# A change to a kernel

A Trainium2 kernel in raw Bass. Each change is traced through the code before it is run; then its result is given, and at the end why.

## The inputs

From the reference program:

~~~python
D_MODEL = 1024
BATCH = 1
SEQ = 256
DEPTH = 2
GRID_W = 64
CTX_LEN = 256
N_MOD = 6
EPS = 1e-6
D_CONV = D_MODEL // 2
CONV_WIDTH = 31
D_POOL = D_MODEL // 2
POOL_WINDOWS = (2, 4, 8, 16)
POOL_GROUP = D_POOL // len(POOL_WINDOWS)
EVEN_IN = 2 * D_CONV + D_POOL
EVEN_MIX = D_CONV + D_POOL
MLA_HEADS = 4
Q_LORA = D_MODEL // 4
KV_LORA = D_MODEL // 8
QK_NOPE = 128
QK_ROPE = 64
V_HEAD = 128
DIFF_HEADS = 4
DIFF_QK = 64
DIFF_V = 128
DIFF_QK_COLS = DIFF_HEADS * 2 * DIFF_QK
Q_COLS = Q_LORA + DIFF_QK_COLS
KV_COLS = KV_LORA + QK_ROPE + DIFF_QK_COLS + DIFF_HEADS * DIFF_V
ODD_IN = Q_COLS + KV_COLS
ODD_MIX = MLA_HEADS * V_HEAD + DIFF_HEADS * DIFF_V
MLA_SCALE = (QK_NOPE + QK_ROPE) ** -0.5
DIFF_SCALE = DIFF_QK ** -0.5
ROPE_BASE = 10000.0
Q_BLOCK = 128
N_EXPERTS = 32
N_GROUPS = 8
EXPERTS_PER_GROUP = N_EXPERTS // N_GROUPS
TOP_K = 2
D_EXPERT = 256
N_EVEN = (DEPTH + 1) // 2
N_ODD = DEPTH // 2
kernel_name = "hybrid_conv_pool_mla_diffattn_moe_dit"
~~~

The reference program's inputs, by name, type and shape:

~~~text
x: float32 [1, 256, 1024]
c: float32 [1, 1024]
ctx: float32 [1, 256, 1024]
c_ctx: float32 [1024]
mod_w: float32 [2, 1024, 6144]
mod_b: float32 [2, 6144]
norm_g: float32 [2, 2, 1024]
even_w_in: float32 [1, 1024, 1536]
conv_dw_w: float32 [1, 31, 512]
conv_dw_b: float32 [1, 512]
conv_ln_g: float32 [1, 512]
conv_ln_b: float32 [1, 512]
pool_w: float32 [1, 4, 128, 128]
pool_scale: float32 [1, 512]
even_w_out: float32 [1, 1024, 1024]
odd_w_in: float32 [1, 1024, 1984]
mla_g_cq: float32 [1, 256]
mla_w_uq: float32 [1, 256, 768]
mla_g_ckv: float32 [1, 128]
mla_w_ukv: float32 [1, 128, 1024]
qk_g_mla: float32 [1, 2, 192]
qk_g_diff: float32 [1, 2, 64]
diff_lambda: float32 [1, 4, 64]
diff_sub_g: float32 [1, 128]
odd_w_out: float32 [1, 1024, 1024]
router_w: float32 [1024, 32]
router_b: float32 [32]
moe_w_gate: float32 [2, 32, 1024, 256]
moe_w_up: float32 [2, 32, 1024, 256]
moe_w_down: float32 [2, 32, 256, 1024]
~~~

## The kernel

This version passes the check below. Parts that the changes do not touch are left out, as marked.

~~~python
from contextlib import ExitStack
import math
import numpy as np
import concourse.bass as bass
from concourse import mybir
P = 128
D = 1024
KC = D // P
NT = 4
HALF = 256
TOK = 512
N_MOD = 6
# ... lines 13 to 21 left out
ST = 64
# ... lines 23 to 49 left out
def constants():
# ... lines 51 to 73 left out
    row, col = (t // 64).astype(np.float32), (t % 64).astype(np.float32)
# ... lines 75 to 81 left out
R_TAPS = 128
# ... lines 83 to 104 left out
    for kind in OIN:
# ... lines 106 to 139 left out
        at = free.pop(0)
# ... lines 141 to 151 left out
def generator_kernel(nc, a, out):
    STREAM = stream_plan()
    where = {u: n for n, u in enumerate(STREAM)}
    PLACES = slot_plan(STREAM)
    with ExitStack() as ctx:
# ... lines 157 to 159 left out
        def sem(name):
            if name not in sems:
                sems[name] = ctx.enter_context(nc.semaphore(name))
            return sems[name]
# ... lines 164 to 167 left out
        csg = sb("csg", [P, 16])
        mods = sb("mods", [P, 2, N_MOD, KC, 2])
        gsc = sb("gsc", [P, 2, 2, KC, 2])
        rw = sb("rw", [P, KC, EXPERTS])
        X = sb("X", [P, NT, D])
# ... lines 173 to 175 left out
        GB = sb("GB", [P, 2, D])
        pw = GB[:, :, :].rearrange("p a d -> p (a d)")[:, 1088:1600].rearrange("p (g d) -> p g d", g=4)
        MR = sb("MR", [P, 2, 512])
        rows = MR[:, 0, 0:384].rearrange("p (b d) -> p b d", b=3)
        WORK = sb("WORK", [P, 8576])
# ... lines 181 to 186 stand in the diff
            s, e = CONST[name]
            return cst[:, s + lo:(e if hi is None else s + hi)]
        ident = C("ident")
        used = [0]
        def cut(n):
            used[0] += n
            return small[:, used[0] - n:used[0]]
        ss = cut(4)
        rstd = cut(4)
        XS = {"a": B[:, :].rearrange("p (i d) -> p i d", i=NT), "m": WORK[:, 0:4096].rearrange("p (i d) -> p i d", i=NT)}
# ... lines 197 to 261 left out
        PBANK = (0, 1, 4, 5)
# ... lines 263 to 279 left out
        ROW_GATES = [GB[:, 1, 0:512], GB[:, 1, 512:1024], MR[:, 0, :], MR[:, 1, :]]
# ... lines 281 to 289 left out
        last_tok = csg[:, 0:2]
        SPREAD = [(t, h) for t in range(NT) for h in (0, 1)]
# ... lines 292 to 294 left out
        PP = wk[:, 2288:2288 + 2176].rearrange("p (g s t) -> p g s t", g=4, s=2)
        CV = wk[:, 4464:4464 + 2048].rearrange("p (m t) -> p m t", m=4)
        ACC = [wk[:, 6512 + 512 * i:7024 + 512 * i] for i in (0, 1)]
        SGL = [wk[:, 7536 + 512 * i:8048 + 512 * i] for i in (0, 1)]
# ... lines 299 to 306 stand in the diff
                self.eng, self.s, self.n = eng, sem(name), 0
            def __call__(self, ins):
                self.n += 1
                ins.then_inc(self.s, 1)
# ... lines 311 to 314 left out
        SUMS = [[MR[:, h, :] for h in (0, 1)], [B[:, 2048 + 512 * h:2560 + 512 * h] for h in (0, 1)],
                [B[:, 3072 + 512 * h:3584 + 512 * h] for h in (0, 1)], [wk[:, 512 * h:512 * h + 512] for h in (0, 1)]]
        SUM_STEPS = {6: 2, 7: 1, 8: 3, 9: 1, 11: 9, 13: 9, 14: 5}
        def freed(n):
# ... lines 319 to 323 left out
            if u[0] == "win":
                return ("glu_mm", 4 * u[1] + 4) if u[1] < 2 else ("pool_mm", 4)
            if u[0] == "wout":
                return "out_mm", 8 * u[1] + (u[2] + 1) * (4, 2)[u[1]]
            if u[0] == "oin":
                return "proj_mm", 1 + max(i for i, it in enumerate(ITEMS) if it[0] == u[1])
# ... lines 330 to 353 left out
        ssq = cut(16)
        rs = cut(16)
        ssr = cut(4)
        mx = cut(4)
        nb = cut(4)
        es = cut(4)
        ri = cut(16)
        oss = cut(2)
# ... lines 362 to 368 stand in the diff
        def count(i, kinds):
            return sum(it[0] in kinds for it in ITEMS[:i])
        OUT_BANKS = ((4, 5, 6), (0, 1))
        NORMED = ("kd", "ckv", "ql", "qd", "qm", "kvm")
        BLOCKS = {"kd": 4, "qd": 4, "ckv": 1, "ql": 2, "qm": 3, "kvm": 3}
        def project_pe(pe, loaded, sum_columns):
            def source(i):
# ... lines 376 to 380 left out
                dst = bank[PBANK[i % 4]]
                if kind in OIN:
# ... lines 383 to 387 left out
                    for k in range(KC):
                        mm = pe.matmul(dst[:, 0:hi - lo], hT[:, k, t * P:(t + 1) * P], w[:, k, :], start=k == 0, stop=k == KC - 1)
                else:
                    n = where[("lora",)]
                    lora = pieces(n)[0]
                    if kind == "kvm" and t == 0 and p == 0:
                        loaded(pe, n)
                        pe.wait_ge(sem("cols"), sum(it[0] in ("ckv", "ql") for it in ITEMS))
                    if kind == "qm":
                        for k in range(2):
                            mm = pe.matmul(dst[:, 0:384], cqT[:, k, (t - 2) * P:(t - 1) * P],
                                           lora[:, 768 * k + 384 * p:768 * k + 384 * p + 384], start=k == 0, stop=k == 1)
                    else:
                        mm = pe.matmul(dst[:, :], ckvT[:, t * P:(t + 1) * P], lora[:, 1536 + 512 * p:2048 + 512 * p],
                                       start=True, stop=True)
                mm.then_inc(sem("proj_mm"), 1)
            def turn(i):
# ... lines 405 to 408 left out
                if c >= 2:
                    pe.wait_ge(sem("cols"), c - 1)
# ... lines 411 to 428 left out
        def attention_pe(pe, sum_rows):
            pe.wait_ge(sem("cols"), count(99, NORMED))
# ... lines 431 to 473 left out
            def turn_o(i):
# ... lines 475 to 477 left out
                pe.transpose(bank[6][:, 0:P], OR[i % 2], ident).then_inc(sem("o_turned"), 1)
# ... lines 479 to 490 left out
        def attention_scalar(act, gate_rows):
            def cols(i):
# ... lines 493 to 515 left out
                ins.then_inc(sem("cols"), 1)
# ... lines 517 to 550 left out
            def o_cols(i):
# ... lines 552 to 556 left out
                else:
                    act.wait_ge(sem("pv_mm"), i + 1)
                    act.activation(to, bank[VBANK[i % 2]][:, 0:P], ACT.Copy).then_inc(sem("o_cols"), 1)
# ... lines 560 to 566 left out
            def turned_probs(i):
# ... lines 568 to 570 left out
                act.activation(PT[i % 2], bank[4][:, :], ACT.Copy).then_inc(sem("pt_done"), 1)
# ... lines 572 to 582 left out
            gate_rows("a1", (1,), (2, 3))
        def moe_scalar(act, L, gate_rows, hcols, experts):
            nt, c, over, ntile = moe_plan(L)
            score = routing(L)["score"]
            if L == 0:
                act.wait_ge(sem("logit_parts"), 2)
                act.activation(MR[:, 0, 0:HALF], bank[0][:, 0:HALF], ACT.Copy).then_inc(sem("logit_rows"), 1)
            act.wait_ge(sem("logit_parts"), (3, 5)[L])
            act.activation(MR[:, 0, nt * P - HALF:nt * P], bank[1][:, 0:HALF], ACT.Copy).then_inc(sem("logit_rows"), 1)
# ... lines 592 to 594 left out
            act.wait_ge(sem("raw_scaled"), L + 1)
            act.activation(score[:, 32 * (nt - 2):32 * nt], score[:, 32 * (nt - 2):32 * nt], ACT.Sigmoid).then_inc(sem("scored"), 1)
            H2 = h2_order(nt)
            def h_rows(part):
                for n in part:
                    t, h = H2[n]
                    act.wait_ge(sem("h2_turned"), 8 * L + n + 1)
                    act.activation(B[:, 1024 * t + 512 * h:1024 * t + 512 * h + 512], bank[2 * (n % 2)][:, :], ACT.Copy).then_inc(sem("h2_rows"), 1)
            if L == 0:
                hcols("m0", 1, range(4), LAST_BANKS)
# ... lines 605 to 613 stand in the diff
                    act.activation(hw[:, 2048:3072].rearrange("p (s k j) -> p k s j", s=2, k=KC)[:, 4 * h:4 * h + 4],
                                   bank[7 - 7 * h][:, :].rearrange("p (k s j) -> p k s j", k=4, s=2), ACT.Copy).then_inc(sem("first_cols"), 1)
                else:
                    for k in range(4):
                        ins = act.activation(HG[1][0][:, 4 * h + k, :], bank[7 - 7 * h][:, ST * k:ST * k + ST], ACT.Identity,
                                             bias=mods[:, 1, 3, 4 * h + k, 1:2], scale=gsc[:, 1, 1, 4 * h + k, 1:2])
                    ins.then_inc(sem("first_cols"), 1)
            if L == 0:
                gate_rows(0, (3, 4))
# ... lines 623 to 645 left out
        def overflow_scalar(act, L):
            n = overflow_count(act, L)
            with act.If(n > 0):
                with act.Fori(0, n) as j:
                    for q in range(2):
# ... lines 651 to 653 left out
                        act.activation(HET[0].rearrange("p f s -> p (f s)"), bank[3][:, 0:DE], ACT.Copy).then_inc(sem(f"over_het{L}"), 1)
# ... lines 655 to 698 left out
        def overflow_vector(dve, L):
            c = moe_plan(L)[1]
            n = overflow_count(dve, L)
            with dve.If(n > 0):
# ... lines 703 to 705 left out
                with dve.Fori(0, n) as j:
# ... lines 707 to 709 left out
                    if L == 0:
                        g0, gd, s0, sd = ROW_GATES
                        mk = msk[:, bass.ds(j + 8 * c, 1)]
                        dve.scalar_tensor_tensor(out=OXS, in0=gd, scalar=mk, in1=g0, op0=ALU.mult, op1=ALU.add).then_inc(sem("over_t10"), 1)
# ... lines 714 to 724 left out
                    else:
                        dve.tensor_tensor(by_half(HG[1][0]), turned_halves(), by_half(gsc[:, 1, 1, :, 1:2].to_broadcast([P, KC, ST])), ALU.mult).then_inc(sem("over_t11"), 1)
                        dve.wait_ge(sem("over_t11"), 4 * j + 1)
                        dve.tensor_tensor(HG[1][0], HG[1][0], mods[:, 1, 3, :, 1:2].to_broadcast([P, KC, ST]), ALU.add).then_inc(sem("over_hg1"), 1)
# ... lines 729 to 748 left out
        def take_old(pool, L, dst, i):
            rows_ = moe_plan(L)[0] * P
            return pool.indirect_dma_start(dst, None, xa.rearrange(HALVES, h=2), bass.IndirectOffsetOnAxis(ap=smalli[:, i:i + 1], axis=0),
                                           bounds_check=2 * rows_ - 1, oob_is_err=False)
        def put_new(pool, L, src, i):
            rows_ = moe_plan(L)[0] * P
            dst = (xa, out[0])[L].rearrange(HALVES, h=2)
            return pool.indirect_dma_start(dst, bass.IndirectOffsetOnAxis(ap=smalli[:, i:i + 1], axis=0), src, None,
# ... lines 757 to 781 left out
                    pool.wait_ge(sem(f"over_stored{L}"), 16 * j + 16)
            with pool.Else():
                pool.nop()
            pool.nop()
# ... lines 786 to 792 stand in the diff
        LAST_BANKS = (4, 6, 7, 1)
        shifted = MR[:, 1, 256:256 + EXPERTS]
        shift_rows = MR[0:2, 1, 288:288 + EXPERTS]
        rws = MR[:, 1, 0:KC * EXPERTS].rearrange("p (k e) -> p k e", k=KC)
        RAWT = [B[:, 2048 + 1024 * j:3072 + 1024 * j] for j in (0, 1)]
        def x_tiles(tag):
            return (2, 3) if tag == "m1" else (0, 1, 2, 3)
        def norm_of(tag):
            return int(tag[1]), int(tag[0] == "m"), 3 * int(tag[0] == "m")
        def stream_cols(tag):
            return [(1, 0, 256)] if tag == "m1" else [(0, 0, 256), (1, 256, 512)]
        @block.sync
        def _(sp):
            def load(n, pairs):
# ... lines 807 to 831 left out
                if STREAM[n][0] == "gu" and STREAM[n][2] >= EXPERTS - 2:
                    (dst, src), = pairs
                    sp.dma_start(dst[:, 0:2048], src[:, 0:2048]).then_inc(sem(f"weights_in{at}"), 16)
                    if STREAM[n][2] == EXPERTS - 1:
                        for i in (n - 1, n):
                            (dst, src), = expert_sources(STREAM[i][1], STREAM[i][2], i, "gu")
                            sp.dma_start(dst[:, 2048:4096], src[:, 2048:4096]).then_inc(sem("last_halves"), 16)
                    return
                if STREAM[n][0] == "down" and STREAM[n][2] == STEPS - 1:
                    (dst, src), = pairs
                    sp.dma_start(dst[:, 0:2048], src[:, 0:2048]).then_inc(sem(f"weights_in{at}"), 16)
                    sp.dma_start(dst[:, 2048:4096], src[:, 2048:4096]).then_inc(sem("last_down"), 16)
                    return
                for dst, src in pairs:
                    sp.dma_start(dst, src).then_inc(sem(f"weights_in{at}"), 16)
            def save_rows(L):
                sp.wait_ge(sem("x_added"), (8, 20)[L])
                for j, t in enumerate(x_tiles(f"m{L}")):
                    sp.dma_start(xa[j * P:(j + 1) * P, :], X[:, t, :]).then_inc(sem("x_saved"), 16)
            sp.dma_start(rows[96:128, 0, :], a["norm_g"].rearrange("i n (c p) -> (i n c) p", p=P)).then_inc(sem("rows_in"), 16)
            sp.dma_start(rows[0:96, 0, :], a["mod_b"].rearrange("i (v p) -> (i v) p", p=P)).then_inc(sem("rows_in"), 16)
            sp.dma_start(rows[0:124, 1, :], a["conv_dw_w"][0].rearrange("t (c p) -> (t c) p", p=P)).then_inc(sem("rows_in"), 16)
# ... lines 854 to 867 left out
        def _(pe):
            pe.wait_ge(sem("rows_in"), 16 * 14)
# ... lines 870 to 872 left out
            pe.transpose(bank[7][:, 256:294], rows[0:NROWS3, 2, :], ident[0:NROWS3, 0:NROWS3]).then_inc(sem("par_turned"), 1)
# ... lines 874 to 910 left out
            def sum_rows():
                pe.wait_ge(sem("sum_done"), 4 * TAPS + 2 * KC)
                pe.wait_ge(sem("exp_done"), len(UNITS))
                for h in range(2):
                    pe.matmul(bank[2 + h][:, :], C("ones").to_broadcast([P, P]), SUMS[0][h], start=True, stop=True).then_inc(sem("gate_mms"), 1)
            def sum_moe_rows():
                pe.wait_ge(sem("sum_done"), 4 * TAPS + 8 * KC)
                pe.wait_ge(sem("gate_rows"), gates_before("a1") + 1)
                for h in range(2):
                    mm = pe.matmul(bank[2][ST * h:ST * h + ST, :], C("ones").to_broadcast([P, ST]), SUMS[3][h], start=True, stop=True)
                mm.then_inc(sem("gate_mms"), 1)
# ... lines 922 to 945 left out
            def turn_raw(L, j):
                pe.wait_ge(sem("x_added"), (7, 19)[L] + j)
                for h in range(2):
                    if j == 1 and h == 1:
                        pe.wait_ge(sem("logit_rows"), (1, 4)[L])
                    for k in range(4):
                        mm = pe.transpose(bank[RAW_BANKS[j][h]][:, k * P:(k + 1) * P], X[:, 2 + j, 512 * h + k * P:512 * h + (k + 1) * P], ident)
                    mm.then_inc(sem("raw_turned"), 1)
            def shift_row(L):
                for k in range(KC):
                    mm = pe.matmul(bank[7][0:2, 0:EXPERTS], mods[:, L, 3, k, :], rw[:, k, :], start=k == 0, stop=k == KC - 1)
                mm.then_inc(sem("logit_parts"), 1)
            def turn_last(tag, ks):
                at = 4 * (tag == "m0")
                pe.wait_ge(sem("xs"), 4 * nth(tag) + 2 + at // 2)
                for k in ks:
                    if k >= 4:
                        pe.wait_ge(sem("ht_0"), ht_before(tag, 0) + at + k - 3)
                    for j in range(2):
                        mm = pe.transpose(bank[LAST_BANKS[k % 4]][:, j * P:(j + 1) * P], XS["m"][:, 2 + j, k * P:(k + 1) * P], ident)
                    mm.then_inc(sem("turned"), 1)
            def gates(tag, L, v, streams, banks):
                n = 0
                for s in streams:
                    for h in range(2):
                        for c in range(4):
                            mm = pe.matmul(bank[banks[n]][:, c * P:(c + 1) * P],
                                           mods[:, L, v, 4 * h + c, s:s + 1].to_broadcast([P, P]), ident, start=True, stop=True)
                        mm.then_inc(sem("gate_mms"), 1)
                        n += 1
            def moe_gates(banks):
                for n, col in enumerate((mods[:, 0, 5, :, 0:1], gdiff.unsqueeze(2))):
                    for c in range(4):
                        for h in range(2):
                            k = 4 * h + c
# ... lines 981 to 995 stand in the diff
                    w = slot(n)
                    loaded(pe, n)
                    for j, t in enumerate(tiles):
# ... lines 999 to 1006 left out
            def route(L):
# ... lines 1008 to 1012 left out
                def turn_logits(n, b, tiles):
                    pe.wait_ge(sem("logit_rows"), n)
                    for j, t in enumerate(tiles):
                        mm = pe.matmul(bank[b][:, j * 32:j * 32 + 32], MR[:, 0, t * P:(t + 1) * P], C("sel32"), start=True, stop=True)
                    mm.then_inc(sem("logits"), 1)
                if L == 0:
                    for i in range(2):
                        pe.wait_ge(sem(f"ht_{i}"), ht_before("m0", i) + 4)
# ... lines 1021 to 1023 left out
                pe.matmul(bank[4][:, 0:EXPERTS], ident[0:2, 1:2].to_broadcast([2, P]), shift_rows, start=True, stop=True)
# ... lines 1025 to 1031 left out
                def h_rows(part):
                    for n in part:
# ... lines 1034 to 1040 left out
                        for k in range(4):
                            mm = pe.transpose(bank[2 * (n % 2)][:, k * P:(k + 1) * P], hT[:, 4 * h + k, t * P:(t + 1) * P], ident)
                        mm.then_inc(sem("h2_turned"), 1)
                if L == 0:
                    turn_last("m0", range(4))
                    h_rows(range(2))
                    turn_last("m0", range(4, KC))
# ... lines 1048 to 1051 left out
                pe.matmul(bank[5][:, 0:n8], C("lower"), G[:, 0:n8], start=True, stop=False)
                for s in range(nt):
                    mm = pe.matmul(bank[5][:, 8 * s + 8:n8].rearrange("p (b g) -> p b g", g=8), C("ones").to_broadcast([P, P]),
                                   G[:, 8 * s:8 * s + 8].unsqueeze(1).to_broadcast([P, nt - s, 8]), start=False, stop=s == nt - 1)
# ... lines 1056 to 1062 stand in the diff
                for h in range(2):
                    if L == 0:
                        pe.wait_ge(sem("h2_rows"), 6 + 2 * h)
                    for k in range(4):
# ... lines 1067 to 1080 left out
            def experts(L):
                c = moe_plan(L)[1]
                G0, U0 = GROUPS * L, STEPS * L
                def turn_rows(g, s):
# ... lines 1085 to 1094 left out
                    for i in range(4):
                        mm = pe.transpose(bank[0][:, i * P:(i + 1) * P], XSG[L][s][:, i * P:(i + 1) * P], ident)
                    mm.then_inc(sem(f"hg_turned_{s}"), 1)
                def gate_up(u, s, middle=None):
# ... lines 1099 to 1110 left out
                    dst = bank[7] if s else bank[1 + u % 2]
# ... lines 1112 to 1121 left out
                def turn_hidden(u, s):
                    if u == 0 and s == 0:
                        pe.wait_ge(sem("gate_rows"), gates_before(f"m{L}") + (2, 1)[L])
# ... lines 1125 to 1208 left out
            def pool_rows(g):
# ... lines 1210 to 1216 left out
                mm.then_inc(sem("pool_mm"), 1)
# ... lines 1218 to 1238 left out
            gates("a0", 0, 2, (0, 1), (0, 1, 2, 3))
# ... lines 1240 to 1242 left out
            for g in range(4):
                pe.wait_ge(sem("pooled"), g + 1)
                pe.matmul(bank[4 + g][:, :], pw[:, g, :], mixT[:, g, :], start=True, stop=True).then_inc(sem("pool_mm"), 1)
            def out_half(i, ks):
                h, j = divmod(i, NT)
# ... lines 1248 to 1257 left out
            pe.wait_ge(sem("gate_rows"), 4)
            for t in range(NT):
                for m in range(4):
                    mm = pe.transpose(bank[t][:, m * P:(m + 1) * P], CV[:, m, t * P:(t + 1) * P], ident)
# ... lines 1262 to 1265 left out
            for m in range(4):
                for t in range(NT):
                    mm = pe.transpose(bank[m][:, t * P:(t + 1) * P], LNS[:, t, m * P:(m + 1) * P], ident)
                mm.then_inc(sem("ln_turned"), 1)
            mod_turn(6)
            for i in range(8):
# ... lines 1272 to 1282 stand in the diff
            turn_pair("m0", 0, range(4, KC))
            turn_raw(0, 0)
            turn_raw(0, 1)
            for i in range(2):
                pe.wait_ge(sem(f"ht_{i}"), ht_before("m0", i) + 4)
# ... lines 1288 to 1291 left out
            turn_pair("a1", 0, range(4))
            mod(7)
            turn_pair("a1", 0, range(4, KC))
            turn_pair("a1", 1, range(KC))
            for i in range(2):
                pe.wait_ge(sem(f"ht_{i}"), ht_before("a1", i) + 8)
# ... lines 1298 to 1309 left out
        def _(act):
            r1 = "(o p) -> o p"
            for r, n, src in ((R_CCTX, 8, a["c_ctx"].rearrange(r1, p=P)), (R_C, 8, a["c"][0].rearrange(r1, p=P)),
# ... lines 1313 to 1316 left out
                act.dma_start(rows[r - 256:r - 256 + n, 2, :], src).then_inc(sem("rows_in"), 16)
            act.wait_ge(sem("par_ready"), 1)
            act.activation(csg[:, :], par[:, R_CCTX:R_CCTX + 16], ACT.Sigmoid).then_inc(sem("sig_done"), 1)
            def square_rows(tag, order):
                if tag == "a0":
                    act.wait_ge(sem("x_in"), 64)
                for j in order:
                    t = x_tiles(tag)[j]
                    if tag[0] == "m":
                        act.wait_ge(sem("x_added"), 16 * norm_of(tag)[0] + len(x_tiles(tag)) + j + 1)
                    if tag == "a1":
                        act.wait_ge(sem("x_added"), 8 + 2 * t + 2)
                    act.activation(XS[tag[0]][:, t, :], X[:, t, :], ACT.Square,
                                   accum_out=ss[:, t:t + 1]).then_inc(sem("ss"), 1)
            def mod_copy(i):
                act.wait_ge(sem("mod_mm"), i + 1)
                act.activation(MR[:, i % 2, :], bank[MOD_BANK[i]][:, :], ACT.Copy).then_inc(sem("mod_rows"), 1)
# ... lines 1334 to 1340 left out
            def hcols(tag, i, ks=range(0, KC, 2), banks=(0, 1, 2, 3)):
                L, n, v = norm_of(tag)
                act.wait_ge(sem("gsc"), 2 * L + n + 1)
                s, lo, hi = stream_cols(tag)[i]
                for k in ks:
                    u = KC * i + k
                    act.wait_ge(sem("turned"), 16 * nth(tag) + u + 1)
                    if tag == "m0" and u == 6:
                        act.wait_ge(sem("x_added"), 7)
                    act.activation(hT[:, k, lo:hi], bank[banks[u % 4]][:, 0:HALF], ACT.Identity,
                                   bias=mods[:, L, v, k, s:s + 1], scale=gsc[:, L, n, k, s:s + 1]).then_inc(sem("ht_0"), 1)
            def shift_row(L):
                act.wait_ge(sem("logit_parts"), (1, 4)[L])
                act.activation(shift_rows, bank[7][0:2, 0:EXPERTS], ACT.Copy).then_inc(sem("logit_rows"), 1)
            def raw_cols(L, j, h):
                act.wait_ge(sem("raw_turned"), 4 * L + 2 * j + h + 1)
                act.activation(RAWT[j][:, 512 * h:512 * h + 512], bank[RAW_BANKS[j][h]][:, :], ACT.Copy).then_inc(sem("raw_cols_0"), 1)
            def gate_rows(tag, streams, banks):
                n = 0
                for s in streams:
                    for h in range(2):
                        act.wait_ge(sem("gate_mms"), gates_before(tag) + n + 1)
                        act.activation(GB[:, s, 512 * h:512 * h + 512], bank[banks[n]][:, :], ACT.Copy)\
                           .then_inc(sem("gate_rows"), 1)
                        n += 1
            def moe_gate_rows(L, banks):
                for n, b in enumerate(banks):
                    act.wait_ge(sem("gate_mms"), gates_before(f"m{L}") + n + 1)
                    act.activation(GM[n], bank[b][:, :], ACT.Copy).then_inc(sem("gate_rows"), 1)
            def experts(L):
# ... lines 1371 to 1376 left out
                def hidden_cols(u, s):
                    act.wait_ge(sem(f"he_turned_{s}"), U0 + u + 1)
                    act.activation(HET[s].rearrange("p f s -> p (f s)"), bank[3 + s][:, 0:DE], ACT.Copy).then_inc(sem(f"het_{s}"), 1)
# ... lines 1380 to 1414 left out
            for u in range(0, 2 * KC, 2):
                i, k = divmod(u, KC)
                act.wait_ge(sem("turned"), u + 1)
                act.activation(hT[:, k, 256 * i:256 * i + 256], bank[u % 4][:, 0:HALF], ACT.Copy).then_inc(sem("ht_0"), 1)
            mod_copy(1)
            act.wait_ge(sem("gsc"), 1)
            act.wait_ge(sem("ht_0"), 8)
            for k in range(0, KC, 2):
                for s, lo, hi in stream_cols("a0"):
                    act.activation(hT[:, k, lo:hi], hT[:, k, lo:hi], ACT.Identity,
                                   bias=mods[:, 0, 0, k, s:s + 1], scale=gsc[:, 0, 0, k, s:s + 1]).then_inc(sem("ht_0"), 1)
# ... lines 1426 to 1430 left out
            def pool_in(g):
                act.wait_ge(sem("pool_mm"), g + 1)
                act.activation(PP[:, g, :, PADP:PADP + HALF], bank[4 + g % 2][:, :].rearrange("p (s t) -> p s t", s=2), ACT.Copy)\
# ... lines 1434 to 1442 left out
            act.wait_ge(sem("pads"), 2)
# ... lines 1444 to 1452 left out
            for g in range(4):
                act.wait_ge(sem("pool_mm"), 4 + g + 1)
                act.activation(mixT[:, 4 + g, :], bank[4 + g][:, :], ACT.Identity, scale=par[:, R_PSC + g:R_PSC + g + 1])\
                   .then_inc(sem("pool_out"), 1)
            gate_rows("a0", (0, 1), (0, 1, 2, 3))
            mod_copy(6)
            for m in range(4):
                act.wait_ge(sem("ln_turned"), NT + m + 1)
                if m >= 2:
                    act.wait_ge(sem("mix_done"), m - 1)
# ... lines 1463 to 1468 stand in the diff
            hcols("m0", 0, (4, 6))
            raw_cols(0, 0, 0)
            raw_cols(0, 0, 1)
            raw_cols(0, 1, 0)
            square_rows("m0", (3,))
            moe_scalar(act, 0, moe_gate_rows, hcols, experts)
            square_rows("a1", range(4))
            mod_copy(7)
            hcols("a1", 0)
            hcols("a1", 1)
            attention_scalar(act, gate_rows)
            moe_gate_rows(1, (2,))
            square_rows("m1", (0,))
# ... lines 1482 to 1486 left out
            square_rows("m1", (1,))
            moe_scalar(act, 1, moe_gate_rows, hcols, experts)
        def attention_vector(dve, link, mod_sum, sum_columns):
            tt, ts, red = dve.tensor_tensor, dve.tensor_scalar, dve.tensor_reduce
            la = brow[:, B_LAM:B_LAM + 256].rearrange("p (a b d) -> p a b d", a=2, b=2)
            dve.wait_ge(sem("brow_in"), 64)
            dve.wait_ge(sem("ht_1"), ht_before("a1", 1) + 8)
# ... lines 1494 to 1496 left out
            def rope(rows_, n, t, out_):
                r4 = rows_.rearrange("p (n a d) -> p n a d", n=n, a=2)
                cosb = C("cos", 32 * (t - 2), 32 * (t - 1)).unsqueeze(1).to_broadcast([P, 2 * n, 32])
                sinb = C("sin", 32 * (t - 2), 32 * (t - 1)).unsqueeze(1).to_broadcast([P, 2 * n, 32])
# ... lines 1501 to 1507 left out
                tt(o4[:, :, 0, :], c4[:, :, 0, :], s4[:, :, 1, :], ALU.subtract)
# ... lines 1509 to 1523 left out
            def rows_of(i):
# ... lines 1525 to 1538 left out
                if kind == "kvm":
                    two = src[:, :].rearrange("p (h d) -> p h d", h=2)[:, :, 0:P]
                    tt(qn[:, 0:256].rearrange("p (h d) -> p h d", h=2), two, rb_, ALU.mult).then_inc(sem("item_dve"), 1)
                    tt(rt.rearrange("p (h d) -> p h d", h=2), KR[:, t, :].unsqueeze(1).to_broadcast([P, 2, 64]),
                       r.unsqueeze(2).to_broadcast([P, 2, 64]), ALU.mult).then_inc(sem("rows_done"), 1)
# ... lines 1544 to 1623 left out
        def _(dve):
# ... lines 1625 to 1628 left out
            dve.memset(YP[:, :, :, PADC + HALF:], 0.0).then_inc(sem("pads"), 1)
            dve.memset(PP[:, :, :, 0:PADP], 0.0)
            dve.memset(PP[:, :, :, PADP + HALF:], 0.0).then_inc(sem("pads"), 1)
            dve.wait_ge(sem("pads"), 2)
# ... lines 1633 to 1637 left out
            tt(cs[:, :, 0:2].rearrange("p k s -> p s k"), csg.rearrange("p (s k) -> p s k", s=2),
               par[:, R_CCTX:R_CCTX + 16].rearrange("p (s k) -> p s k", s=2), ALU.mult).then_inc(sem("par_ready"), 1)
            def mod_columns(i):
                L, v = MOD_PAIRS[i]
                r = R_MODB + 48 * L + 8 * v
                dve.wait_ge(sem("mod_turned"), i + 1)
                tt(mods[:, L, v, :, :].rearrange("p (h c) s -> p h c s", h=2), bank[7][:, 0:16].rearrange("p (c h s) -> p h c s", c=4, h=2),
                   par[:, r:r + 8].rearrange("p (h c) -> p h c", h=2).unsqueeze(3).to_broadcast([P, 2, 4, 2]), ALU.add).then_inc(sem("mod_cols"), 1)
            def mod_sum(n):
# ... lines 1647 to 1653 stand in the diff
                    dve.wait_ge(sem("sum_done"), 4 * TAPS + n - 1)
                w, c, acc = columns(unit, 1024 * (k % 4) + 512 * h, 512), cs[:, k, 1:2], SUMS[j][h]
                if k == 0 and j in (1, 2):
                    ins = ts(acc, w, c, None, ALU.mult)
# ... lines 1658 to 1660 left out
            def sum_columns(j, n):
                r = R_MODB + 48 + 8 * (j + 2)
                dve.wait_ge(sem("mod_turned"), 7 + j + n)
                tt(mods[:, 1, j + 2:j + 2 + n, :, :].rearrange("p v k s -> p (v k) s"),
                   bank[7][:, 16 * j:16 * (j + n)].rearrange("p (k s) -> p k s", s=2),
                   par[:, r:r + 8 * n].unsqueeze(2).to_broadcast([P, 8 * n, 2]), ALU.add).then_inc(sem("mod_cols"), 1)
            def norm_scale(L, n):
                dve.wait_ge(sem("mod_cols"), (2, 5, 8, 9)[2 * L + n])
                g = par[:, R_NORM + 16 * L + 8 * n:R_NORM + 16 * L + 8 * n + 8]
                for s in range(2):
                    ins = dve.scalar_tensor_tensor(out=gsc[:, L, n, :, s], in0=mods[:, L, 3 * n + 1, :, s], scalar=1.0, in1=g, op0=ALU.add, op1=ALU.mult)
                ins.then_inc(sem("gsc"), 1)
# ... lines 1673 to 1676 left out
            def norm_rows(tag):
                L, n, v = norm_of(tag)
                if tag == "a1":
# ... lines 1680 to 1685 left out
            def hcols(tag, i, ks):
                L, n, v = norm_of(tag)
                dve.wait_ge(sem("gsc"), 2 * L + n + 1)
                s, lo, hi = stream_cols(tag)[i]
                for k in ks:
                    u = KC * i + k
                    dve.wait_ge(sem("turned"), 16 * nth(tag) + u + 1)
                    ts(hT[:, k, lo:hi], bank[u % 4][:, 0:HALF], gsc[:, L, n, k, s:s + 1], mods[:, L, v, k, s:s + 1],
                       ALU.mult, ALU.add).then_inc(sem("ht_1"), 1)
            def raw_weights(L):
                dve.wait_ge(sem("gsc"), 2 * L + 2)
                dve.wait_ge(sem("pool_w_in"), 32)
                dve.wait_ge(sem("gate_mms"), gates_before(f"a{L}") + (4, 2)[L])
                tt(rws, rw[:, :, :], gsc[:, L, 1, :, 1:2].to_broadcast([P, KC, EXPERTS]), ALU.mult)
            def raw_logits(L):
# ... lines 1701 to 1709 left out
                else:
                    dve.wait_ge(sem("rstd"), 4 * nth("m1") + 2)
# ... lines 1712 to 1716 left out
                ins.then_inc(sem("raw_scaled"), 1)
            def add_out(L, streams):
                nj = 2 * len(streams)
                dve.wait_ge(sem("gate_rows"), gates_before(f"a{L}") + 2 * len(streams))
                for h in range(2):
                    for j in range(nj):
                        i = h * nj + j
                        last = i == 2 * nj - 1
                        if i >= 2:
                            dve.wait_ge(sem("x_added"), 16 * L + i - 1 + last)
# ... lines 1727 to 1731 left out
                        if last:
                            x = X[:, NT - 1, 512:1024]
                            dve.wait_ge(sem("out_used"), 8 * L + i + 1)
                            tt(x, x, OUTT[L][i % 2], ALU.add).then_inc(sem("x_added"), 1)
# ... lines 1736 to 1739 left out
            def route(L):
                nt, c, over, ntile = moe_plan(L)
                r = routing(L)
                dve.wait_ge(sem("brow_in"), 64)
# ... lines 1744 to 1749 left out
                m1, m2, m3 = (r["m12"][:, nt * 8 * i:nt * 8 * i + nt * 8] for i in range(3))
# ... lines 1751 to 1834 left out
                tt(brhs[:, 0:nv * nt * ntile].rearrange("p (t v n) -> p t v n", t=nt, v=nv), mask.unsqueeze(2).to_broadcast([P, nt, nv, ntile]),
                   vals.unsqueeze(3).to_broadcast([P, nt, nv, ntile]), ALU.mult).then_inc(sem("onehot"), 1)
# ... lines 1837 to 1854 left out
            def experts(L):
                c = moe_plan(L)[1]
                G0, U0 = GROUPS * L, STEPS * L
                def rows_in(g):
                    name, before = ROWS_IN[g % 3]
                    dve.wait_ge(sem(name), (32 * (g // 3) + 32, before + 16 * (g // 3) + 16)[L])
                def scaled_rows(g, s):
# ... lines 1862 to 1868 left out
                    g0, gd, s0, sd = ROW_GATES
# ... lines 1870 to 1873 left out
                def group_cols(g, s):
                    dve.wait_ge(sem(f"hg_turned_{s}"), turned_by(L, g))
                    if L == 1:
                        link(tt(by_half(HG[1][0]), turned_halves(), by_half(gsc[:, 1, 1, :, 1:2].to_broadcast([P, KC, ST])), ALU.mult))
                        tt(HG[1][0], HG[1][0], mods[:, 1, 3, :, 1:2].to_broadcast([P, KC, ST]), ALU.add).then_inc(sem("hg_0"), 1)
# ... lines 1879 to 1888 left out
                def out_rows(g, s):
# ... lines 1890 to 1901 left out
                    rows_in(g)
                    dve.tensor_tensor(YO[s], YO[s], XR[L][g % 3][s], ALU.add).then_inc(sem(f"y_rows_{s}"), 1)
                def last_places():
                    for i in range(2):
                        dve.wait_ge(sem(f"hg_turned_{i}"), GROUPS - 1)
                    for i in range(2):
                        for t in range(NT):
                            ins = ts(LAST_HOT[i][:, t * P:t * P + P], C("iota128"), last_tok[:, i:i + 1], float(NOROW - t * P), ALU.subtract, ALU.is_equal)
# ... lines 1910 to 1912 left out
                        out_rows(g, 1)
                    with dve.Else():
                        bump(dve, [("vector_chain", 1), ("y_used_1", 1)] + [("y_rows_1", 1)] * (g < GROUPS - 1))
                    dve.nop()
# ... lines 1917 to 1922 stand in the diff
                    hidden(u, 0)
                    if q == 0 and g:
                        out_rows(g - 1, 0)
                        if c == 2:
# ... lines 1927 to 1952 left out
            for j in range(4):
                scaled("a0", j)
# ... lines 1955 to 1961 left out
            dve.wait_ge(sem("gsc"), 1)
            dve.wait_ge(sem("ht_1"), 8)
            for k in range(1, KC, 2):
                for s, lo, hi in stream_cols("a0"):
                    ts(hT[:, k, lo:hi], hT[:, k, lo:hi], gsc[:, 0, 0, k, s:s + 1], mods[:, 0, 0, k, s:s + 1],
                       ALU.mult, ALU.add).then_inc(sem("ht_1"), 1)
            for m in range(4):
# ... lines 1969 to 1973 left out
                for j in range(TAPS):
                    col = R_TAPS + 4 * j + m
                    src, w, acc = YP[:, m, :, j:j + HALF], par[:, col:col + 1], s3(ACC[j % 2])
# ... lines 1977 to 1988 left out
            for t in range(NT):
                dve.wait_ge(sem("ln_turned"), t + 1)
                link(dve.bn_stats(stats[:, 6 * t:6 * t + 6], bank[t][:, :]))
                dve.bn_aggr(mv[:, 2 * t:2 * t + 2], stats[:, 6 * t:6 * t + 6]).then_inc(sem("ln_stats"), 1)
            dve.wait_ge(sem("ln_rstd"), 1)
            for t in range(NT):
                ts(LNS[:, t, :], bank[t][:, :], mv[:, 2 * t:2 * t + 1], lrs[:, t:t + 1], ALU.subtract, ALU.mult).then_inc(sem("ln_rows"), 1)
            dve.wait_ge(sem("mod_cols"), 6)
            tt(gdiff, mods[:, 0, 5, :, 1], mods[:, 0, 5, :, 0], ALU.subtract)
            for m in range(4):
                dve.wait_ge(sem("sig_done"), m + 6)
                tt(mixT[:, m, :], mixT[:, m, :], SGL[m % 2], ALU.mult).then_inc(sem("mix_done"), 1)
# ... lines 2001 to 2008 stand in the diff
            raw_logits(0)
            route(0)
            experts(0)
            overflow_vector(dve, 0)
            for n, (t, h) in enumerate(SPREAD):
                dve.wait_ge(sem("ln_turned"), 2 * NT + n + 1)
                dve.wait_ge(sem(("x_in", "x_back")[t // 2]), (96, 32)[t // 2])
                x = X[:, t, 512 * h:512 * h + 512]
                tt(x, x, bank[SPREAD_BANKS[n]][:, :], ALU.add).then_inc(sem("x_added"), 1)
            norm_rows("a1")
# ... lines 2019 to 2027 left out
        def _(pool):
            link = Chain(pool, "pool_chain")
            pool.dma_start(cst[:, :], a["const"][:, 0:NCONST - 4 * HALF]).then_inc(sem("const_in"), 16)
            def power(dst, src, n, scale, name):
                link(pool.tensor_scalar(dst, src, scale, EPS, ALU.mult, ALU.add))
                pool.tensor_tensor(dst, dst, C("half", 0, 1).to_broadcast([P, n]), ALU.pow).then_inc(sem(name), 1)
# ... lines 2034 to 2040 left out
            def add_out(L, tiles):
                for h in range(2):
                    for j, t in enumerate(tiles):
                        i = h * len(tiles) + j
                        if i < 2 * len(tiles) - 1:
                            pool.wait_ge(sem("out_used"), 8 * L + i + 1)
                            x = X[:, t, 512 * h:512 * h + 512]
                            pool.tensor_tensor(x, x, OUTT[L][i % 2], ALU.add).then_inc(sem("x_added"), 1)
                        if h == 1:
# ... lines 2050 to 2055 stand in the diff
                        pool.wait_ge(sem(f"y_rows_{s}"), (GROUPS - 1) * L + g + 1)
                        put_new(pool, L, YO[s], 48 + g * c + s).then_inc(sem(f"y_stored_{s}"), 16)
                def take_group(g):
                    for s in range(c):
# ... lines 2060 to 2075 left out
            rstd_of("a0")
# ... lines 2077 to 2081 left out
            for at, src in ((B_RB, a["router_b"]), (B_QKM, a["qk_g_mla"][0].rearrange("a d -> (a d)")),
                            (B_QKD, a["qk_g_diff"][0].rearrange("a d -> (a d)")), (B_LAM, a["diff_lambda"][0].rearrange("a d -> (a d)"))):
                n = src.shape[0]
                pool.dma_start(brow[:, at:at + n], src.partition_broadcast(P)).then_inc(sem("brow_in"), 16)
            pool.wait_ge(sem("const_in"), 32)
            for g, w in enumerate(WINDOWS):
# ... lines 2088 to 2091 left out
                while k < w:
                    width -= k
                    dst = TA if src is not TA else TB
                    link(pool.tensor_tensor(dst[:, :, 0:width], src[:, :, 0:width], src[:, :, k:k + width], ALU.add))
                    src, k = dst, 2 * k
                dst = TA if src is not TA else TB
# ... lines 2098 to 2100 left out
                pool.tensor_tensor(s3, dst[:, :, 0:HALF], PP[:, g, :, PADP:PADP + HALF], ALU.subtract).then_inc(sem("pooled"), 1)
            pool.wait_ge(sem("ln_stats"), NT)
# ... lines 2103 to 2109 left out
            pool.dma_start(MR[0:1, :, :].rearrange("p a d -> p (a d)"), a["mod_b"][1:2, 2 * D:3 * D]).then_inc(sem("brow_in"), 16)
# ... lines 2111 to 2121 left out
            pool.dma_start(wk[0:1, 0:1024], a["mod_b"][1:2, 5 * D:6 * D]).then_inc(sem("brow_in"), 16)
# ... lines 2123 to 2131 left out
def packed(inputs):
    def cols(w, pieces):
# ... lines 2134 to 2164 left out
~~~

## The check

Each version is built for the chip and then run in the instruction-level simulator with its race detector on. The run must end, and the outputs must be finite and agree with the reference within bounds. A version can fail by a data race, a semaphore race, a deadlock, NaN or inf, wrong values, a read of memory that it has not written, or a refusal by the build. The simulator fills memory that was never written with NaN and refuses most reads of bytes that still belong to an earlier tile.

## Change 1, to the kernel above

~~~diff
--- before.py
+++ after.py
@@ -181,6 +181,7 @@
         small = sb("small", [P, 860])
         smalli = sb("smalli", [P, 72], U32)
         bank = [ctx.enter_context(nc.psum_tensor(f"bank{i}", [P, 512], F32)) for i in range(8)]
+        gd = nc.dram_tensor("gate_rows", (32, P), F32, kind="Internal").ap()
         xa = nc.dram_tensor("x_rows", (TOK, D), F32, kind="Internal").ap()
         HALVES = "t (h c) -> (t h) c"
         def C(name, lo=0, hi=None):
@@ -299,8 +300,9 @@
         TA = GB[:, 0, 0:544].rearrange("p (s t) -> p s t", s=2)
         TB = GB[:, :, :].rearrange("p a d -> p (a d)")[:, 544:1088].rearrange("p (s t) -> p s t", s=2)
         LNS = hT[:, 0:4, :]
-        stats = cut(24)
-        mv = cut(8)
+        gate_cols = cut(32)
+        stats, mv = gate_cols[:, 0:24], gate_cols[:, 24:32]
+        gate_parts = MR[0:32, 1, 384:512]
         lrs = cut(4)
         class Chain:
             def __init__(self, eng, name):
@@ -362,7 +364,6 @@
         ors = cut(2)
         lam = cut(8)
         gdiff = cut(8)
-        gsc_diff, shift_diff = csg[:, 8:16], mv
         subs = cut(1)
         lamp = OR[0]
         OUTT = [[hw[:, 3072:3584], MR[:, 0, :]], [wk[:, 1024:1536], wk[:, 1536:2048]]]
@@ -605,9 +606,6 @@
                 h_rows(range(2))
                 hcols("m0", 1, range(4, KC), LAST_BANKS)
                 h_rows(range(2, 8))
-                for n, b in enumerate((1, 3, 4, 6)):
-                    act.wait_ge(sem("gate_mms"), gates_before("r0") + n + 1)
-                    act.activation(ROW_GATES[n], bank[b][:, :], ACT.Copy).then_inc(sem("gate_rows"), 1)
             for h in range(2):
                 act.wait_ge(sem("first_mm"), 2 * L + h + 1)
                 if c == 2:
@@ -786,7 +784,7 @@
         def nth(tag):
             return ("a0", "m0", "a1", "m1").index(tag)
         def gates_before(tag):
-            return {"a0": 0, "r0": 4, "m0": 8, "a1": 10, "m1": 12}[tag]
+            return {"a0": 0, "m0": 4, "a1": 6, "m1": 8}[tag]
         def ht_before(tag, i):
             return {"a0": (0, 0), "m0": (16, 16), "a1": (28, 20), "m1": (36, 28)}[tag][i]
         RAW_BANKS = ((4, 6), (5, 7))
@@ -981,15 +979,6 @@
                             mm = pe.matmul(bank[banks[n]][ST * h:ST * h + ST, c * P:(c + 1) * P], col[:, k, :].to_broadcast([P, ST]), ident,
                                            start=True, stop=True)
                     mm.then_inc(sem("gate_mms"), 1)
-            def row_gates(banks):
-                cols = (gsc[:, 0, 1, :, 0:1], gsc_diff.unsqueeze(2), mods[:, 0, 3, :, 0:1], shift_diff.unsqueeze(2))
-                for n, col in enumerate(cols):
-                    for c in range(4):
-                        for h in range(2):
-                            k = 4 * h + c
-                            mm = pe.matmul(bank[banks[n]][ST * h:ST * h + ST, c * P:(c + 1) * P], col[:, k, :].to_broadcast([P, ST]), ident,
-                                           start=True, stop=True)
-                    mm.then_inc(sem("gate_mms"), 1)
             def project_out(L, lhs, tiles):
                 for h in range(2):
                     n = where[("wout", L, h)]
@@ -1056,7 +1045,6 @@
                 mm.then_inc(sem("ranks"), 1)
                 if L == 0:
                     h_rows(range(4, 8))
-                    row_gates((1, 3, 4, 6))
                 pe.wait_ge(sem("first_hot"), L + 1)
                 pe.wait_ge(sem("mod_cols"), (7, 9)[L])
                 w = ST * c
@@ -1272,11 +1260,15 @@
                 if i >= 3:
                     pe.wait_ge(sem("out_used"), i - 2)
                     out_half(i, range(4))
+                if i == 4:
+                    pe.wait_ge(sem("ln_stats"), NT + 1)
+                    pe.transpose(bank[7][0:32, P:2 * P], gate_cols, ident).then_inc(sem("pool_mm"), 1)
                 for k in range(4, KC):
                     if i == 0:
                         pe.wait_ge(sem("mix_done"), k - 3)
                     if i == 7 and k == 6:
                         turn_pair("m0", 0, range(4))
+                        pe.wait_ge(sem("pads"), 3)
                         shift_row(0)
                     mm = out_half(i, (k,))
                 mm.then_inc(sem("out_mm"), 1)
@@ -1463,6 +1455,10 @@
                 gb = dict(bias=par[:, R_LNB + m:R_LNB + m + 1], scale=par[:, R_LNG + m:R_LNG + m + 1])
                 act.activation(mixT[:, m, :], bank[m][:, :], ACT.Identity, **gb)
                 act.activation(SGL[m % 2], bank[m][:, :], ACT.Sigmoid, **gb).then_inc(sem("sig_done"), 1)
+            act.wait_ge(sem("pool_mm"), 9)
+            act.activation(gate_parts, bank[7][0:32, P:2 * P], ACT.Copy).then_inc(sem("pads"), 1)
+            act.wait_ge(sem("pads"), 3)
+            act.dma_start(gd[:, :], gate_parts).then_inc(sem("rows_in"), 16)
             square_rows("m0", range(3))
             hcols("m0", 0, (0, 2))
             shift_row(0)
@@ -1647,7 +1643,7 @@
                 j, k, h = n // (2 * KC), n // 2 % KC, n % 2
                 unit = where[("mod",) + SUMMED[j] + (k // 4,)]
                 if n in (0, 6 * KC):
-                    dve.wait_ge(sem("brow_in"), 96 if n else 80)
+                    dve.wait_ge(sem("brow_in"), 224 if n else 208)
                 if n % KC == 0:
                     loaded(dve, unit)
                 if n >= 2:
@@ -1917,6 +1913,8 @@
                 if L == 0:
                     link(dve.memset(YO[1], 0.0))
                 dve.wait_ge(sem("gate_rows"), gates_before(f"m{L}") + (2, 1)[L])
+                if L == 0:
+                    dve.wait_ge(sem("brow_in"), 192)
                 two = [second_tile(dve, L, g) for g in range(GROUPS)] if c == 2 else None
                 for u in range(STEPS):
                     g, q = divmod(u, 2)
@@ -2001,8 +1999,10 @@
             mod_columns(6)
             norm_scale(0, 1)
             dve.wait_ge(sem("gsc"), 2)
-            tt(gsc_diff, gsc[:, 0, 1, :, 1], gsc[:, 0, 1, :, 0], ALU.subtract)
-            tt(shift_diff, mods[:, 0, 3, :, 1], mods[:, 0, 3, :, 0], ALU.subtract)
+            for at, v in ((0, gsc[:, 0, 1]), (16, mods[:, 0, 3])):
+                dve.tensor_copy(gate_cols[:, at:at + 8], v[:, :, 0])
+                ins = tt(gate_cols[:, at + 8:at + 16], v[:, :, 1], v[:, :, 0], ALU.subtract)
+            ins.then_inc(sem("ln_stats"), 1)
             raw_weights(0)
             add_out(0, (0, 1))
             hcols("m0", 0, (5, 7))
@@ -2050,6 +2050,14 @@
                             rstd_tile(f"m{L}", j)
             def experts(L):
                 nt, c, over, ntile = moe_plan(L)
+                if L == 0:
+                    pool.wait_ge(sem("x_added"), 8)
+                    pool.wait_ge(sem("raw_scaled"), 1)
+                    pool.wait_ge(sem("rows_in"), 15 * 16)
+                    for n, dst in enumerate(ROW_GATES):
+                        for h in range(2):
+                            row = gd[8 * n + 4 * h:8 * n + 4 * h + 4, :].rearrange("c p -> (c p)")
+                            pool.dma_start(dst[ST * h:ST * h + ST, :], row.partition_broadcast(ST)).then_inc(sem("brow_in"), 16)
                 pool.wait_ge(sem("slots_ready"), L + 1)
                 def store(g):
                     for s in range(c):
~~~

### Trace

1. The hunks, in order:
- `gd`, a DRAM tensor (32, 128), is new.
- `stats` and `mv` become views of `gate_cols` (32 columns). `gate_parts` is `MR[0:32, 1, 384:512]`.
- `gsc_diff` and `shift_diff` go.
- ScalarE's four `ROW_GATES` copies and their `gate_rows` increments go.
- `gates_before` becomes 0, 4, 6, 8.
- PE's `row_gates` and its call go (banks 1, 3, 4, 6, `gate_mms`).
- PE gains a transpose to `bank[7][0:32, 128:256]` at i == 4 (waits `ln_stats` 5, increments `pool_mm`), and a `pads` 3 wait.
- ScalarE copies to `gate_parts` (`pads`), then a DMA to `gd` (`rows_in`).
- The `mod_sum` waits rise by 128. DVE `experts(0)` waits `brow_in` 192.
- DVE fills `gate_cols` and increments `ln_stats`.
- Pool `experts(0)` issues eight DMAs on `brow_in`, before `slots_ready`.

2. Values. `gate_cols` holds gsc stream 0 at 0:8, the gsc difference at 8:16, shift stream 0 at 16:24 and the shift difference at 24:32. Row 8n+4h+c of `gd` is therefore chunk k = 4h+c of gate n. For n=0, h=0, rows 0:4 flatten to 512 values for partitions 0:64. For n=1, h=1, rows 12:16 go to partitions 64:128. For n=3, h=1, rows 28:32 are the last. The removed PE loop used k = 4h+c on partitions 64h at columns c*P, the same layout. `g0, gd, s0, sd = ROW_GATES` agrees. Those `gd` names are local to their functions and do not rebind the DRAM tensor that ScalarE writes and Pool reads.

3. Is `gate_cols` safe over `stats` and `mv`? Pool's reading of `mv` precedes `ln_rstd`. DVE's `LNS` reads complete before `ln_rows`, and `mix_done` depends on the turned rows. The new writes follow `dve.wait_ge(sem("gsc"), 2)`. All 32 columns are written before the fifth `ln_stats` increment, on an in-order engine. Pool's wait for 4 precedes `ln_rstd`, which DVE needed before reaching this point, so the fifth increment cannot meet that wait.

4. Bank 7. `mod_columns(6)` reads `bank[7][:, 0:16]` before DVE gives `ln_stats` 5, so PE's transpose follows that read. The output has 32 partitions by 128 fp32, input [128, 32], legal. PE's `shift_row(0)` in the same bank follows `pads` 3, raised by the ScalarE copy. No engine pair is left open there.

5. Counts. `pool_mm` reaches 4 from the projections and 8 from the second loop, so 9 is the transpose. `pads` had 2 increments, so 3 is the ScalarE copy. `rows_in` had 14 DMAs = 224; the PE wait for 224 long precedes the new one, and Pool waits 240. `gate_rows` after removal: 4 + 2 = 6 for m0, matching `gates_before("m0") + 2` and `"a1": 6`.

6. Deadlock? PE at i = 4 needs `out_used` 2 and `ln_stats` 5; DVE gives the latter before `add_out(0)`. ScalarE waits for `pool_mm` 9 before squaring; `xs` is needed by PE only at i = 7. At i = 7, `pads` 3 depends on work from i = 4. Pool waits `raw_scaled` 1, whose producer precedes `route(0)`. No printed cycle.

7. Targets of the eight DMAs. `GB[:, 1, :]` was the stream-1 gate and `MR[:, 0, :]` was `OUTT[0][1]`; `x_added` 8 covers their consumption. `MR[:, 1, :]` holds `rws`, `shifted`, `shift_rows` and `gate_parts`. The last is read by the DMA that gives `rows_in` 240. `MR[:, 0, :]` also holds the logit rows that PE turns; `raw_scaled` follows the raw logits, and PE is in order. Some of `raw_logits` and PE's `route` is left out, so that ordering is only partly printed.

8. `brow_in` before the new DMAs. Four Pool DMAs load `brow`: `.then_inc(sem("brow_in"), 16)` for B_RB, B_QKM, B_QKD, B_LAM, total 64. DVE's `route(L)` has `dve.wait_ge(sem("brow_in"), 64)`, which guards those rows. Which increments can meet it in `route(0)`? Before the change, the next increment was the `mod_b` row toward 80, whose DVE wait belongs to the later sums.

9. Now Pool issues eight further DMAs on `brow_in` after `x_added` 8, `raw_scaled` 1 and `rows_in` 240. DVE order is `raw_logits(0)`, which ends in `ins.then_inc(sem("raw_scaled"), 1)`, then `route(0)`, which waits for 64. Pool's gate can therefore open before DVE has passed that wait. `rows_in` 240 is ScalarE's DMA and says nothing of `brow_in`. Does any printed line make Pool or DVE observe 64 earlier? Pool waits `const_in` 32, `ln_stats`, `x_added`; none concerns `brow_in`. Omitted lines could, but none is printed.

10. By hand: suppose the B_RB DMA is still incomplete, with the other three at 48 in total. One new gate DMA completes and adds 16. The wait for 64 passes and DVE may read router bias not landed. The Trainium skill's page "DMA: Bandwidth & Descriptors" says two in-flight DMAs sharing a semaphore can have a later one's completions fill the count for an earlier, and DMAs through one engine are not ordered. Long elapsed time makes the bad value unlikely, but it is no ordering edge.

11. The waits above 64: 192 = 64 + 128 needs all twelve; 208 and 224 are 80 and 96 plus 128. These totals close provided the `mod_b` rows come after, as their printed position in Pool's body indicates.

12. Weighing: layout, bank 7 and deadlock all close. The open place is the `brow_in` 64 wait in `route(0)`, which different increments can now meet on any schedule. The left-out raw-logit lines carry lesser risk. The forecast is a semaphore race reported on `brow_in`, with some chance that an unseen earlier wait orders it.

Verdict before the run: it fails with a semaphore race (chance of passing: 42 in 100).

### Result

The version failed with a semaphore race.

~~~text
SemaphoreRace: Pool (I-7765) increments semaphore 234:brow_in from 64 to 80 and is not ordered after DVE (I-5694)'s wait for it >= 64, which can be met by Pool (I-7684) (incremented it to 16), Pool (I-7685) (incremented it to 32), Pool (I-7686) (incremented it to 48), Pool (I-7687) (incremented it to 64) and also by Pool (I-7685) (incremented it to 32), Pool (I-7686) (incremented it to 48), Pool (I-7687) (incremented it to 64) and this update: on hardware the wait may pass after either.
~~~

## Trying a fix

Steps 8 to 10 found this fault: DVE (I-5694)'s wait for 64 can count Pool (I-7765)'s new gate DMA instead of Pool (I-7684). Pool must observe `brow_in` 64 before issuing the eight DMAs; this keeps the totals 192, 208 and 224.

~~~diff
--- before.py
+++ after.py
@@ -2054,4 +2054,5 @@
                     pool.wait_ge(sem("x_added"), 8)
                     pool.wait_ge(sem("raw_scaled"), 1)
+                    pool.wait_ge(sem("brow_in"), 64)
                     pool.wait_ge(sem("rows_in"), 15 * 16)
                     for n, dst in enumerate(ROW_GATES):
~~~

Every gate increment now comes after all four increments that the wait for 64 counts, so none can stand in for one of them. Pool waits only on its own earlier DMAs, which adds no cycle. The remaining risk is a hidden fault: an unprinted reader of `MR` that `raw_scaled` does not cover, or a later `mod_b` increment that can meet the wait for 192. Both look likely to be ordered, so a pass is favoured. Chance of passing: 81 in 100.

The patched version passed the check.

The pass confirms that Pool's wait closes the reported race and that no further fault shows in the simulator. It does not confirm the chip, where the patched version was not run. The patch cures the fault and keeps the whole change. It gives up only the freedom to issue the gate DMAs before the four `brow` loads land. A separate semaphore for the eight DMAs would be another way to mend it: DVE's wait for 192 would become a wait for 128 on that semaphore, and 208 and 224 would go back to 80 and 96; no run tested it.

## Why change 1 failed

The rule that decides the case is that an increment which a wait for at least a count did not count is safe when ordered after that wait, or after the increments that the wait counted. The message shows the first half, and the passing run bears out the second. The DMA page agrees that a later DMA on a shared semaphore can fill the count for an earlier one.

Before the change, the next `brow_in` increment was the `mod_b` row's, which likely came after DVE's wait through lines left out. On a chip the early pass could let DVE read `brow` rows that have not landed. This needs a load still in flight at that late point, so it is improbable in time, but nothing orders it (not run).

The trace in hindsight. The trace's forecast was right. Steps 8 to 10 decided it and hold. Step 9 left room for an earlier observation of 64 on left-out lines; the message settles that none orders the increment. Step 7 left the order around `MR[:, 0, :]` partly open. The patched version makes the same accesses, with only Pool's wait added, and the checker found no race there. The counts in steps 5 and 11 and the absence of a deadlock in step 6 are likewise borne out in the simulator by that pass.

To carry over. When a change adds DMAs to a semaphore that already has waits at lower values, check for each such wait that the new increments are ordered after that wait, or after the increments that it counted. A wait for that value on the issuing engine, before it issues the new DMAs, is one way to get this order.
